# A change to a kernel

A Trainium2 kernel in raw Bass. Each change is traced through the code before it is run; then its result is given, and at the end why.

## The inputs

From the reference program:

~~~python
D_MODEL = 1024
BATCH = 1
SEQ = 256
DEPTH = 2
DEC_BATCH = 8
DEC_SEQ = 1
PAST_LEN = 1024
PAGE_SIZE = 128
BRANCH_W = D_MODEL // 2
HEAD_DIM = 64
ROPE_THETA = 500000.0
EPS = 1e-6
NEG = -1e30
FORCE = 1e9
Q_BLOCK = 128
HG_HEADS = 4
HG_K = BRANCH_W // HG_HEADS
HG_V = BRANCH_W // HG_HEADS
HG_CHUNK = 64
DSA_HEADS = BRANCH_W // HEAD_DIM
DSA_KV_HEADS = 2
IDX_HEADS = 8
IDX_DIM = 64
DSA_TOPK = 256
NSA_HEADS = BRANCH_W // HEAD_DIM
NSA_KV_HEADS = 2
CMP_BLOCK = 32
CMP_STRIDE = 16
CMP_HIDDEN = HEAD_DIM
SEL_BLOCK = 64
SEL_TOPN = 16
WINDOW = 512
DSA_KV_W = DSA_KV_HEADS * HEAD_DIM
NSA_KV_W = NSA_KV_HEADS * HEAD_DIM
IN_SPLITS = (
    HG_HEADS * HG_K, HG_HEADS * HG_K, HG_HEADS * HG_V, BRANCH_W,
    DSA_HEADS * HEAD_DIM, DSA_KV_W, DSA_KV_W, IDX_HEADS * IDX_DIM, IDX_DIM, IDX_HEADS, BRANCH_W,
    NSA_HEADS * HEAD_DIM, NSA_KV_W, NSA_KV_W, NSA_KV_W, NSA_KV_W, NSA_KV_W, NSA_KV_W, NSA_HEADS * 3, BRANCH_W,
    D_MODEL, D_MODEL, D_MODEL,
)
def setup_inputs(seed: int = 0) -> dict:
    key = jax.random.key(seed)
    ks = jax.random.split(key, 20)
    nrm = lambda k, shape, scale: scale * jax.random.normal(k, shape, jnp.float32)
    n_pages = PAST_LEN // PAGE_SIZE
    n_used = DEC_BATCH * n_pages
    n_phys = n_used + (n_used + 3) // 4
    page_table = jax.random.permutation(ks[2], n_phys)[:n_used].reshape(DEC_BATCH, n_pages).astype(jnp.int32)
    wc = min(WINDOW, PAST_LEN)
    return {
        'x_prompt': nrm(ks[0], (BATCH, SEQ, D_MODEL), 1.0),
        'x_sample': nrm(ks[1], (DEC_BATCH, DEC_SEQ, D_MODEL), 1.0),
        'cache_kv': nrm(ks[3], (DEPTH, n_phys, PAGE_SIZE, CACHE_W), 1.0),
        'page_table': page_table,
        'state_win': nrm(ks[4], (DEPTH, DEC_BATCH, wc, WIN_W), 1.0),
        'state_hgrn': nrm(ks[5], (DEPTH, DEC_BATCH, HG_HEADS, HG_K, HG_V), 0.3),
        'norm_g': 1.0 + nrm(ks[6], (DEPTH, D_MODEL), 0.02),
        'w_in': nrm(ks[7], (DEPTH, D_MODEL, IN_COLS), D_MODEL ** -0.5),
        'hgrn_lb_logits': nrm(ks[8], (DEPTH, HG_HEADS * HG_K), 0.5),
        'hgrn_onorm_g': 1.0 + nrm(ks[9], (DEPTH, HG_HEADS * HG_V), 0.02),
        'dsa_qk_norm_g': 1.0 + nrm(ks[10], (DEPTH, 2, HEAD_DIM), 0.02),
        'dsa_idx_k_norm_g': 1.0 + nrm(ks[11], (DEPTH, IDX_DIM), 0.02),
        'nsa_qk_norm_g': 1.0 + nrm(ks[12], (DEPTH, 4, HEAD_DIM), 0.02),
        'nsa_cmp_pe': nrm(ks[13], (DEPTH, 2, CMP_BLOCK, HEAD_DIM), 0.1),
        'nsa_cmp_w1': nrm(ks[14], (DEPTH, 2, CMP_BLOCK * HEAD_DIM, CMP_HIDDEN), (CMP_BLOCK * HEAD_DIM) ** -0.5),
        'nsa_cmp_b1': nrm(ks[15], (DEPTH, 2, CMP_HIDDEN), 0.01),
        'nsa_cmp_w2': nrm(ks[16], (DEPTH, 2, CMP_HIDDEN, HEAD_DIM), CMP_HIDDEN ** -0.5),
        'w_branch': nrm(ks[17], (DEPTH, 3, BRANCH_W, D_MODEL), BRANCH_W ** -0.5),
        'w_out': nrm(ks[18], (DEPTH, D_MODEL, D_MODEL), D_MODEL ** -0.5),
    }
def setup_inputs(seed=0):
    import zlib
    import numpy as np
    out = dict(_drawn_inputs(seed))
    spreads = {}
    factors = {'hgrn_onorm_g': 5.776,
     'dsa_qk_norm_g': 7.088,
     'dsa_idx_k_norm_g': 6.094,
     'nsa_qk_norm_g': 4.405,
     'nsa_cmp_pe': 5.228,
     'nsa_cmp_b1': 43.758}
    for name, (base, spread) in spreads.items():
        noise = np.random.default_rng([zlib.crc32(name.encode()), seed]).standard_normal(out[name].shape)
        drawn = base * np.exp(spread * noise) if base else spread * noise
        out[name] = jnp.asarray(drawn.astype(out[name].dtype))
    for name, factor in factors.items():
        out[name] = (out[name] * factor).astype(out[name].dtype)
    return out
~~~

## The kernel

This version passes the check below. Parts that the changes do not touch are left out, as marked.

~~~python
import numpy as np
import concourse.bass as bass
from concourse import mybir
from contextlib import ExitStack
F32 = mybir.dt.float32
I32 = mybir.dt.int32
ALU = mybir.AluOpType
ACT = mybir.ActivationFunctionType
AXX = mybir.AxisListType.X
D = 1024
LP = 256
NS = 8
LT = LP + NS
DEPTH = 2
PAST = 1024
# ... lines 16 to 18 left out
HD = 64
NH = 8
KD = D // 128
TOPK_P, TOPK_S = 64, 256
CB, CS = 32, 16
NCP = (LP - CB) // CS + 1
NCS = (PAST - CB) // CS + 1
SB = 64
NSEL = PAST // SB + 1
# ... lines 28 to 32 left out
ROWS = NS * NH
NU = NS * 4
ST = CS // 2
# ... lines 36 to 38 left out
NPAIR = NS // 2
# ... lines 40 to 45 left out
NZ = 28
# ... lines 47 to 49 left out
SLABS = [
# ... lines 51 to 63 left out
    ("hi1", [(C_HI + 256, 256)], [("V", "hv", 0, 256, 256), ("S", "hv", 0, 256, 0)]),
    ("g00", [(C_HG, 256)], [("Y", 0, 0, 128), ("Y", 1, 128, 128)]),
    ("g01", [(C_HG + 256, 256)], [("Y", 2, 0, 128), ("Y", 3, 128, 128)]),
    _pair("g10", C_DG, 4, 0, "Y"), _pair("g11", C_DG, 4, 1, "Y"),
    _pair("g20", C_NG, 8, 0, "Y"), _pair("g21", C_NG, 8, 1, "Y"),
]
PAIRS = ("iq", "dq", "nq", "g1", "g2")
# ... lines 71 to 78 stand in the diff
GATES = ["g00", "g01", "g10", "g11", "g20", "g21"]
GATE_JOBS = [(n, j) for n in GATES for j in range(2)]
GATE_SLABS = [(f"m{_a}{i}", "mix", _a, i) for _a in range(3) for i in range(4)]
GATE_SLABS += [(f"b{_a}{i}", "branch", _a, i) for _a in range(3) for i in range(2)]
NMIX = 3 * KD
# ... lines 84 to 98 left out
JOB_AT, LAST_JOB, NJOB = {}, {}, 0
# ... lines 100 to 187 left out
SMALL = {}
# ... lines 189 to 194 left out
def small_weights(norm_g, hgrn_lb_logits, hgrn_onorm_g, dsa_qk_norm_g, dsa_idx_k_norm_g, nsa_qk_norm_g, nsa_cmp_pe,
                  nsa_cmp_b1, nsa_cmp_w2):
    m = np.zeros((DEPTH, 128, NSMALL), np.float32)
    for l in range(DEPTH):
        c = {n: m[l, :, o:o + w] for n, (o, w) in SMALL.items()}
        c["gx"][:] = norm_g[l].reshape(KD, 128).T
        gains = np.concatenate([dsa_qk_norm_g[l], dsa_idx_k_norm_g[l][None], nsa_qk_norm_g[l]]).T
# ... lines 202 to 219 left out
K_CMP, K_DSA, K_SEL, NKEY = 0, 2 * ST * 2 * NPB8, 2 * ST * 2 * NPB8 + PAGE, 2 * ST * 2 * NPB8 + 2 * PAGE
PAGE_PARTS = {"keys": (0, 128, NKEY), "vals": (128 * NKEY, 128, 256), "index": (128 * (NKEY + 256), HD, PAGE)}
NPAGE = 128 * (NKEY + 256) + HD * PAGE
def page_blocks(cache_kv):
    n = cache_kv.shape[1]
    cmp = cache_kv[..., 320:576].reshape(DEPTH, n, NPB8, ST, 2, 2, 2, HD)
    cmp = cmp.transpose(0, 1, 4, 7, 5, 3, 2, 6).reshape(DEPTH, n, 128, K_DSA)
# ... lines 227 to 239 left out
def hybrid_step(nc, x_cols, pages_kv, page_table, state_win, win_k, win_v, state_hgrn, weights, small_w, cmp_w1,
                const, gate_rows, y_cols, z_keys, z_vals, p_hgrn, s_win, s_hgrn):
    ctx = ExitStack()
    with ctx:
# ... lines 244 to 268 left out
        gx, gains, lbl_in, gho, b1 = (small[:, SMALL[n][0]:sum(SMALL[n])] for n in ("gx", "gains", "lbl", "gho", "b1"))
# ... lines 270 to 278 left out
        epsb = sb("epsb", [128, 1])
# ... lines 280 to 293 left out
        Z = at(0, NZ, LT)
        vrow = at(7392, 3, 384)
        HVs, HK, od, dqk, FQ = at(11680, 128), at(11808, 128), at(11936, 128), at(12064, NS), at(12192, 4, ROWS)
        VD = at(18208, NS, 128)
        HSQ = at(26528, 4 * LT)
# ... lines 299 to 310 left out
        SQ = (at(18208, 5, LT), at(22168, 4, LT))
        T1 = at(19528, 5, LT)
        T2 = at(20848, 5, LT)
        S = at(14112, NS, 4, 128)
# ... lines 315 to 322 left out
        PT = (at(21280, 2, 512), at(16128, 2, 1024))
# ... lines 324 to 342 left out
        CV = at(25836, NS, 128)
        so = at(23312, 2, 512)
        o3 = at(26860, 4, 4, NS)
        PTc = at(26988, ROWS)
        sc4 = at(27052, 64)
        dr = at(27116, 64)
# ... lines 349 to 371 left out
        def K(name, rows=128):
            o, w = CONST[name]
            return cst[0:rows, o:o + w]
        ident, head_ones, ones = K("ident"), K("head_ones"), K("ones")
        lvl = K("levels").rearrange("p (l t) -> p l t", l=8).bitcast(I32)
        causal = K("causal")
        ps = ctx.enter_context(nc.psum_tensor("ps", [128, 8, 512], F32))
        all_steps = []
        class Steps:
            def __init__(self, name, steps, lead=0):
                self.sem, self.steps, self.done, self.lead = sem(name), list(steps), 0, lead
                self.n = len(self.steps)
                all_steps.append(self)
            def __call__(self, r, step):
                return r * self.n + (self.steps.index(step) + 1 + self.lead * self.n)
            def before(self, r, step):
                assert self.lead
                return r * self.n + (self.steps.index(step) + 1)
            def mark(self, step):
                assert self.steps[self.done % len(self.steps)] == step, (step, self.steps, self.done)
                self.done += 1
                return 1
# ... lines 394 to 409 left out
        proj_ready, proj_free = sem("proj_ready"), sem("proj_free")
        norm_a = Steps("norm_a", [f"sq {k}" for k in range(KD)] + ["rstd"])
        norm_v = Steps("norm_v", ["sum"] + [f"hT {k}" for k in range(KD)])
        xg_v = Steps("xg_v", [f"g {k}" for k in range(KD)])
        iq_v = Steps("iq_v", [f"q {n}" for n in range(4)])
        norm_p = Steps("norm_p", ["sum"])
        grp_a = Steps("grp_a", ["sq k", "rs k", "sq dq", "rs dq", "sq nq", "rs nq"])
        grp_p = Steps("grp_p", ["ss k", "ss dq", "ss nq"])
# ... lines 418 to 424 stand in the diff
        pidx_a = Steps("pidx_a", ["iw"] + [f"relu {h}" for h in range(NH)])
        pidx_v = Steps("pidx_v", [f"acc {h}" for h in range(NH)] + ["mask"])
        sidx_v = Steps("sidx_v", ["qf", "iwd", "iws", "new", "flat", "left out"])
        sidx_p = Steps("sidx_p", ["iwb", "flat"])
        sidx_a = Steps("sidx_a", ["new", "relu"])
        skey_p = Steps("skey_p", [f"dot {u}" for u in range(4)])
        LV = list(range(9))
        hg_a = Steps("hg_a", ["gates", "ln"] + [f"e {i}" for i in LV] + ["far", "o", "kfT", "kd", "sfin", "od", "odT", "sq", "ln ss", "rs"])
        hg_v = Steps("hg_v", ["f", "d 0"] + sum([[f"d {i + 1}"] * (i < 8) + [f"m {i}"]
                     + ([f"a {i - 1}"] if i else ["a diag"]) * (i <= 7) for i in LV], []) + ["fq", "vd", "dqk", "sn 0", "sn 1"])
        hg_p = Steps("hg_p", ["a diag"] + [f"a {i}" for i in range(8)] + ["o", "kfT", "kd", "sfin", "qk", "od", "kv 0", "odT", "kv 1", "ss"])
# ... lines 436 to 451 left out
        dc_p = Steps("dc_p", ["w 0", "w 1", "w 2", "w 3", "new", "s cmp", "t cmp", "imp", "group imp", "PT", "oT"])
        dc_v = Steps("dc_v", [f"sum {p}" for p in range(NPAIR)] + ["s cmp", "n cmp", "imp", "drop", "masked", "new p", "scaled", "ev"])
        dc_a = Steps("dc_a", ["hb 0"] + sum([[f"hid {p}", f"c {p}", f"hb {p + 1}"] for p in range(NPAIR - 2)], [])
# ... lines 455 to 462 left out
        halves = (slice(0, HD), slice(HD, 128))
        HEADS = (0, 4, 1, 5, 2, 6, 3, 7)
        eight = [slice(32 * h, 32 * h + NS) for h in range(4)]
        all4 = slice(0, 96 + NS)
# ... lines 467 to 497 left out
        def page_numbers(engine, odd, seqs=range(NS)):
# ... lines 499 to 509 left out
        def load_keys(engine, l, u, odd, pages, sequences=(0, 1)):
# ... lines 511 to 711 left out
        def _(pe):
# ... lines 713 to 719 left out
            def sum_squares(l):
                pe.wait_ge(norm_v.sem, norm_v(l, "sum"))
                pe.wait_ge(first_in, 16)
                mm(ps[:, 7, 0:LT], ones, SQX[:, 0, :], start=True, stop=True).then_inc(norm_p.sem, norm_p.mark("sum"))
            for l in range(DEPTH):
                def project(name, only=None):
                    slot, use, dmas = SLOT_AT[name]
                    v = slab_view(name)
                    if name != "iq1":
                        pe.wait_ge(slab_in[slot], (l * SLOT_DMAS[slot] + dmas) * 16)
                    jobs = SLAB_OF[name][2]
                    for j, job in enumerate(jobs):
                        if only not in (None, j):
                            continue
                        n = JOB_AT[name, j]
                        if n < 4:
                            if l:
                                pe.wait_ge(nx_v.sem, nx_v(l - 1, f"x {4 + n}"))
                            for k in range(KD):
                                if n == 2 and k % 4 == 0:
                                    pe.wait_ge(iq1_in[k // 4], l * 16 + 16)
                                if n == 2 and k == 4:
                                    sum_squares(l)
                                last = mm(ps[:, n, ranked], stationary(name, job, k), XG[:, k, ranked], start=(k == 0), stop=(k == KD - 1))
                            last.then_inc(proj_ready, 1)
                            continue
                        if n in (4, 5):
                            pe.wait_ge(iq_v.sem, iq_v(l, f"q {n - 4}"))
                        pe.wait_ge(proj_free, l * NJOB + (n + 1))
                        if is_T(job):
                            for k in range(KD):
                                if n == 4:
                                    pe.wait_ge(norm_v.sem, norm_v(l, f"hT {k}"))
                                last = mm(ps[0:job[3], n % 2, 0:LT], v[:, k, job[2]:job[2] + job[3]], hT[:, k, :], start=(k == 0), stop=(k == KD - 1))
                            last.then_inc(proj_ready, 1)
                        elif job[0] == "S":
                            heads = [slab_view(f"hi{i // 2}")[:, :, 128 * (i % 2):128 * (i % 2) + 128] for i in range(4)]
                            for k in range(KD):
                                for i in range(4):
                                    last = mm(ps[eight[i], n % 2, 0:128], hT[:, k, seq_cols], heads[i][:, k, :], start=(k == 0), stop=(k == KD - 1))
                            last.then_inc(proj_ready, 1)
                        else:
                            o, width = job[2], job[3]
                            for t in range(2):
                                for k in range(KD):
                                    last = mm(ps[:, n % 2, t * 256:t * 256 + width], hT[:, k, t * 128:t * 128 + 128],
                                              v[:, k, o:o + width], start=(k == 0), stop=(k == KD - 1))
                            last.then_inc(proj_ready, 1)
# ... lines 768 to 771 left out
                def seven(i):
                    slot, _, dmas = SLOT_AT[SEVEN[i]]
                    a11, a12, a21, a22 = blocks_of(i)
                    b11, b21, b22 = hT[:, 0:4, 0:HT], hT[:, 4:8, 0:HT], hT[:, 4:8, HT:LT]
                    a, b, c = banks_of(i)
                    s1, s2, s4 = (SS7[i % 2][:, x] for x in range(3))
                    pe.wait_ge(slab_in[slot], (l * SLOT_DMAS[slot] + dmas) * 16)
                    if i == 0:
                        pe.wait_ge(iq_v.sem, iq_v(l, "q 3"))
                    elif i == 1:
                        pe.wait_ge(proj_free, l * NJOB + JOB_AT["dkv", 1] + 1 + 2)
                    elif i < 4:
# ... lines 784 to 789 stand in the diff
                    product(a[:, 2], s2, TS7[:, 1]).then_inc(sv_p.sem, sv_p.mark(f"a {i}"))
                    if i in (4, 5):
# ... lines 792 to 797 stand in the diff
                    if i in (4, 5):
# ... lines 799 to 804 stand in the diff
                        if k % 2 == 0:
                            pe.wait_ge(iq_in[k // 2], l * 16 + 16)
                        pe.wait_ge(xg_v.sem, xg_v(l, f"g {k}"))
                        for n, job in enumerate(SLAB_OF["iq0"][2]):
                            if l and k == 0:
# ... lines 810 to 813 left out
                def group(step):
                    name = step[3:]
                    z, n, _, _ = GROUPS[name]
                    pe.wait_ge(grp_a.sem, grp_a(l, f"sq {name}"))
                    if name != "k":
                        pe.wait_ge(grp_a.sem, grp_a(l, f"rs {BEFORE[name]}"))
# ... lines 820 to 826 left out
                for name in FRONT[1:]:
# ... lines 828 to 830 left out
                    if name == "ss k":
                        pe.wait_ge(sv_v.sem, sv_v(l, "c 2"))
                    if name == "nq1":
                        pe.wait_ge(sv_v.sem, sv_v(l, "b 5"))
                    if name in SLAB_OF:
                        project(name)
                    else:
# ... lines 838 to 846 stand in the diff
                    n = 128 if t < 2 else NS
                    cols = slice(t * 128, t * 128 + n)
                    for i, z in enumerate((Z_DV, Z_NSV, Z_NWV)):
                        last = nc.tensor.transpose(ps[0:n, 2 + t, 128 * i:128 * i + 128], Z[:, z, cols], ident)
                last.then_inc(rows_p.sem, rows_p.mark("rows"))
                project("hq0", 1)
# ... lines 853 to 856 left out
                def dots(n):
# ... lines 858 to 860 left out
                    r, j, bank = halves[h // 4], h % 4, 4 + n % 2
# ... lines 862 to 898 left out
                last.then_inc(hg_p.sem, hg_p.mark("a diag"))
# ... lines 900 to 907 left out
                def level(i):
# ... lines 909 to 923 left out
                    last.then_inc(hg_p.sem, hg_p.mark(f"a {i}"))
                level(0)
                project("hi1", 1)
                gates = iter(GATE_JOBS)
                mixes = iter(range(NMIX))
                def arrived(name):
# ... lines 930 to 942 stand in the diff
                    pe.wait_ge(mx_a.sem, mx_a(l, f"m {n}"))
                pe.wait_ge(sidx_a.sem, sidx_a(l, "relu"))
                for q in range(4):
                    h2 = halves[q // 2]
                    last = mm(ps[eight[q], 7, 0:NQ], iwS[h2], RI[h2, (q % 2) * NQ:(q % 2) * NQ + NQ], start=True, stop=True)
# ... lines 948 to 954 left out
                pe.wait_ge(hg_a.sem, hg_a(l, "far"))
                pe.wait_ge(proj_free, l * NJOB + JOB_AT["hi1", 0] + 4)
# ... lines 957 to 961 left out
                last.then_inc(hg_p.sem, hg_p.mark("o"))
# ... lines 963 to 968 left out
                last.then_inc(hg_p.sem, hg_p.mark("kfT"))
                for h in range(4):
                    last = mm(ps[eight[h], 5, 0:128], kT[:, h, seq_cols], ident, start=True, stop=True)
                last.then_inc(hg_p.sem, hg_p.mark("kd"))
                project(*next(gates))
                pe.wait_ge(hg_a.sem, hg_a(l, "kfT"))
# ... lines 975 to 979 left out
                last.then_inc(hg_p.sem, hg_p.mark("sfin"))
                for h in range(4):
                    last = mm(ps[eight[h], 2, 0:NS], Zq[:, h, seq_cols], kT[:, h, seq_cols], start=True, stop=True)
                last.then_inc(hg_p.sem, hg_p.mark("qk"))
# ... lines 984 to 986 left out
                pe.wait_ge(hg_a.sem, hg_a(l, "kd"))
# ... lines 988 to 990 left out
                for h in range(4):
                    last = mm(ps[eight[h], 5, 128:256], dqk[eight[h], :], HVs[eight[h], :], start=False, stop=True)
                last.then_inc(hg_p.sem, hg_p.mark("od"))
                def outer(i):
                    for h in range(4):
                        last = mm(ps[:, (2, 3, 6, 7)[h], :], HK[eight[h], :], VD[eight[h], 4 * i:4 * i + 4, :], start=True, stop=True)
# ... lines 997 to 1005 stand in the diff
                for i in range(3):
                    last = mm(ps[:, (4, 5, 0)[i], 0:352], ones, HSQ[:, i * 352:(i + 1) * 352], start=True, stop=True)
                last.then_inc(hg_p.sem, hg_p.mark("ss"))
                def scores(a, t):
                    _, zq, zk = attn[a]
# ... lines 1011 to 1020 left out
                pe.wait_ge(hg_a.sem, hg_a(l, "ln ss"))
                pe.wait_ge(proj_free, l * NJOB + NJOB + 2)
# ... lines 1023 to 1124 left out
                def compress(u):
                    p, hf = u // 2, u % 2
                    if hf == 0 and p >= 2:
                        pe.wait_ge(dc_a.sem, dc_a(l, f"c {p - 2}"))
# ... lines 1129 to 1136 left out
                def compressed(p):
                    pe.wait_ge(dc_a.sem, dc_a(l, f"hid {p}"))
# ... lines 1139 to 1142 left out
                    last.then_inc(dc_p.sem, dc_p.mark(f"w {p}"))
# ... lines 1144 to 1159 left out
                pe.wait_ge(dc_a.sem, dc_a(l, "c 2"))
# ... lines 1161 to 1164 left out
                pe.wait_ge(dc_a.sem, dc_a(l, "scores"))
                for q in range(4):
                    last = mm(ps[0:ROWS, (0, 1, 2, 4)[q], 0:NQ], K("seq_rows")[eight[q]], dropped[eight[q], 0:NQ], start=True, stop=True)
                last.then_inc(dc_p.sem, dc_p.mark("new"))
                pe.wait_ge(dc_a.sem, dc_a(l, f"c {NPAIR - 1}"))
                for p in range(NPAIR):
                    for e in range(2):
                        last = mm(ps[quarter[e], 3, 0:NCS], queries_of(1, p + NPAIR * e), ckd[:, p + NPAIR * e, :], start=(p == 0), stop=(p == NPAIR - 1))
                last.then_inc(dc_p.sem, dc_p.mark("s cmp"))
# ... lines 1174 to 1189 stand in the diff
                for i in range(4):
                    nc.tensor.transpose(ps[:, 4, i * ROWS:(i + 1) * ROWS], SW[0:ROWS, i * 128:i * 128 + 128], ident[0:ROWS, 0:ROWS])
                nc.tensor.transpose(ps[0:NS, 4, 256:384], dr[:, 24:24 + NS], ident)
                nc.tensor.transpose(ps[0:NS, 4, 384:448], dr[0:ROWS, 32:32 + NS], ident[0:ROWS, 0:ROWS]).then_inc(dc_p.sem, dc_p.mark("PT"))
                mix(3)
                pe.wait_ge(dc_a.sem, dc_a(l, "PT"))
# ... lines 1196 to 1214 left out
                pe.wait_ge(dc_v.sem, dc_v(l, "scaled"))
# ... lines 1216 to 1218 left out
                last.then_inc(dc_p.sem, dc_p.mark("oT"))
                for a in range(3):
                    if a == 1:
                        pe.wait_ge(dc_v.sem, dc_v(l, "ev"))
# ... lines 1223 to 1249 left out
        def _(act):
            A = nc.scalar.activation
# ... lines 1252 to 1256 left out
            act.sem_inc(proj_free, 2)
            small_loads(nc.scalar, 0)
            act.wait_ge(init_done, 2)
            for l in range(DEPTH):
                A(spare[:, :], epsb[:, :], ACT.Ln)
                for k in range(KD):
# ... lines 1263 to 1266 left out
                    A(SQX[:, k, :], xT[:, k, :], ACT.Square).then_inc(norm_a.sem, norm_a.mark(f"sq {k}"))
                act.wait_ge(norm_p.sem, norm_p(l, "sum"))
                A(rstd, ps[:, 7, 0:LT], ACT.Ln, scale=1.0 / D, bias=epsb[:, :])
                act.drain()
                A(rstd, rstd, ACT.Exp, scale=-0.5).then_inc(norm_a.sem, norm_a.mark("rstd"))
                act.sem_inc(proj_free, 4)
                if l == 0:
                    act.wait_ge(lb_v, 1)
                    A(lbl[:, 0:DEPTH, :], lbl[:, 0:DEPTH, :], ACT.Exp).then_inc(lb_a, 1)
                def evacuate(name, only=None):
                    for j, job in enumerate(SLAB_OF[name][2]):
                        if only not in (None, j):
                            continue
                        n = JOB_AT[name, j]
                        act.wait_ge(proj_ready, l * NJOB + (n + 1))
                        src = ps[0:min(job[3], 128), n % 2, 0:LT]
                        if job[0] == "F":
                            copy(fT[:, job[1], :], src).then_inc(proj_free, 1)
                            continue
                        if job[0] == "S":
                            for i in range(4):
                                last = copy(HVs[eight[i], :], ps[eight[i], n % 2, 0:128])
                            last.then_inc(proj_free, 1)
                            continue
                        if name == "ikw":
                            b, i, _ = SQUARES[Z_IK]
                            for h in halves:
                                copy(Z[h, Z_IK, :], ps[0:HD, n % 2, 0:LT])
                                A(SQ[b][h, i, :], ps[0:HD, n % 2, 0:LT], ACT.Square)
                            copy(Z[0:56, Z_IW, :], ps[HD:120, n % 2, 0:LT]).then_inc(proj_free, 1)
                            continue
                        if job[0] == "Y":
                            copy(Y[:, job[1] // 4, job[1] % 4, :], src).then_inc(proj_free, 1)
                            continue
                        if job[1] in SQUARES and job[0] == "T":
                            b, i, group = SQUARES[job[1]]
                            copy(Z[:, job[1], :], src)
                            A(SQ[b][:, i, :], src, ACT.Square).then_inc(proj_free, 1)
                            if job[1] == (Z_NWK if group == "k" else GROUPS[group][0] + 3):
                                act.drain().then_inc(grp_a.sem, grp_a.mark(f"sq {group}"))
                            continue
                        if job[0] == "T":
                            A(Z[0:job[3], job[1], :], src, ACT.Silu if name[:2] == "hq" else ACT.Copy).then_inc(proj_free, 1)
                            continue
                        w, o = job[3], job[4]
                        copy(HV[:, :, o:o + w], ps[:, n % 2, :].rearrange("p (t c) -> p t c", t=2)[:, :, 0:w]).then_inc(proj_free, 1)
                def squares(i):
                    act.wait_ge(sv_v.sem, sv_v(l, f"c {i}"))
                    for job in SLAB_OF[SEVEN[i]][2]:
                        if job[1] in SQUARES:
                            b, c, group = SQUARES[job[1]]
                            A(SQ[b][:, c, :], Z[:, job[1], :], ACT.Square)
                            if job[1] == (Z_NWK if group == "k" else GROUPS[group][0] + 3):
                                act.drain().then_inc(grp_a.sem, grp_a.mark(f"sq {group}"))
# ... lines 1321 to 1330 stand in the diff
                    elif name in SLAB_OF:
# ... lines 1332 to 1346 stand in the diff
                    copy(vrow[0:n, t, :], ps[0:n, 2 + t, 0:384])
                act.drain().then_inc(rows_a.sem, rows_a.mark("rows"))
                evacuate("hq0", 1)
                act.wait_ge(pidx_p.sem, pidx_p(l, "iw"))
                copy(iwP, ps[:, 2, 0:2 * NH].rearrange("p (t h) -> p t h", t=2), IW_SCALE).then_inc(pidx_a.sem, pidx_a.mark("iw"))
# ... lines 1352 to 1355 left out
                def relus(n):
# ... lines 1357 to 1359 left out
                    A(RL[:, n % 2, :], ps[:, 4 + n % 2, 0:384], ACT.Relu).then_inc(pidx_a.sem, pidx_a.mark(f"relu {n}"))
# ... lines 1361 to 1368 left out
                act.drain().then_inc(hg_a.sem, hg_a.mark("gates"))
                act.wait_ge(hg_v.sem, hg_v(l, "f"))
                A(D_, fT[:, :, 0:LP], ACT.Ln).then_inc(hg_a.sem, hg_a.mark("ln"))
                evacuate("hi0")
                DE = (E_, D_)
                for i in range(2):
                    act.wait_ge(hg_v.sem, hg_v(l, f"d {i}"))
                    A(DE[i], DE[i], ACT.Exp).then_inc(hg_a.sem, hg_a.mark(f"e {i}"))
                evacuate("hi1", 0)
                act.wait_ge(skey_p.sem, skey_p(l, "dot 3"))
                A(RI, ps[:, 6, :], ACT.Relu).then_inc(sidx_a.sem, sidx_a.mark("relu"))
# ... lines 1380 to 1382 left out
                def take(bank, func=ACT.Copy):
                    n = next(mixes)
                    act.wait_ge(mx_p.sem, mx_p(l, f"m {n}"))
                    if n == 0:
                        act.wait_ge(rows_out, l * 32 + 32)
                    A(mix_at[n], ps[:, bank, 0:LT], func).then_inc(mx_a.sem, mx_a.mark(f"m {n}"))
                for i in range(2, 9):
                    act.wait_ge(hg_v.sem, hg_v(l, f"d {i}"))
                    A(DE[i % 2], DE[i % 2], ACT.Exp).then_inc(hg_a.sem, hg_a.mark(f"e {i}"))
                    evacuate(*next(gates))
                act.wait_ge(hg_p.sem, hg_p(l, "a 7"))
                copy(AT[:, 2, :, :], ps[:, 6, :].rearrange("p (h t) -> p h t", h=4)).then_inc(hg_a.sem, hg_a.mark("far"))
                evacuate(*next(gates))
                act.wait_ge(hg_p.sem, hg_p(l, "o"))
                for t in range(2):
                    last = copy(HO[:, :, t * 128:t * 128 + 128], ps[:, 6 + t, :].rearrange("p (h t) -> p h t", h=4))
                last.then_inc(hg_a.sem, hg_a.mark("o"))
                evacuate(*next(gates))
                act.wait_ge(hg_p.sem, hg_p(l, "kfT"))
                copy(M_[:, 1, :].rearrange("p (b c) -> p b c", b=2), ps[:, 2:4, :]).then_inc(hg_a.sem, hg_a.mark("kfT"))
                act.wait_ge(hg_p.sem, hg_p(l, "kd"))
                copy(HK[all4], ps[all4, 5, 0:128]).then_inc(hg_a.sem, hg_a.mark("kd"))
                evacuate(*next(gates))
                act.wait_ge(hg_p.sem, hg_p(l, "sfin"))
                copy(cb[:, :, 0:128], ps[:, 4, :].rearrange("p (h v) -> p h v", h=4)).then_inc(hg_a.sem, hg_a.mark("sfin"))
# ... lines 1408 to 1410 left out
                act.wait_ge(hg_p.sem, hg_p(l, "od"))
                copy(od[all4], ps[all4, 5, 128:256]).then_inc(hg_a.sem, hg_a.mark("od"))
                act.wait_ge(hg_p.sem, hg_p(l, "odT"))
                copy(HO[:, :, seq_cols], ps[:, 4, 0:128].rearrange("p (h s) -> p h s", h=4)[:, :, 0:NS]).then_inc(hg_a.sem, hg_a.mark("odT"))
                act.drain()
                A(HSQ, HO.rearrange("p h t -> p (h t)"), ACT.Square).then_inc(hg_a.sem, hg_a.mark("sq"))
                A(spare[:, :], epsb[:, :], ACT.Ln)
                take(1)
                act.wait_ge(hg_p.sem, hg_p(l, "ss"))
                hsq = HSQ.rearrange("p (i c) -> p i c", i=3)
                A(hsq[:, 0:2, :], ps[:, 4:6, 0:352], ACT.Ln, scale=1.0 / 128, bias=epsb[:, :])
                A(hsq[:, 2, :], ps[:, 0, 0:352], ACT.Ln, scale=1.0 / 128, bias=epsb[:, :]).then_inc(hg_a.sem, hg_a.mark("ln ss"))
                act.drain()
                A(HSQ, HSQ, ACT.Exp, scale=-0.5).then_inc(hg_a.sem, hg_a.mark("rs"))
# ... lines 1425 to 1455 left out
                act.wait_ge(cp_v.sem, cp_v(l, "sum"))
# ... lines 1457 to 1466 left out
                A(SC, SC, ACT.Exp).then_inc(cp_a.sem, cp_a.mark("e"))
# ... lines 1468 to 1483 left out
                def shift(p):
# ... lines 1485 to 1487 left out
                    copy(hb[hi], pair_blocks(p, lo)[:, :, 0:NCS, 1]).then_inc(dc_a.sem, dc_a.mark(f"hb {p}"))
                def hidden(p):
                    act.wait_ge(dc_v.sem, dc_v(l, f"sum {p}"))
# ... lines 1491 to 1493 left out
                    last.then_inc(dc_a.sem, dc_a.mark(f"hid {p}"))
                def take_compressed(p):
                    act.wait_ge(dc_p.sem, dc_p(l, f"w {p}"))
                    copy(ckd.rearrange("p (e q) n -> p q e n", e=2)[:, p], ps[:, 6 + p % 2, 0:2 * NCS].rearrange("p (e n) -> p e n", e=2))
                    copy(CV[0:NCS].rearrange("p (e q) n -> p q e n", e=2)[:, p], ps[0:NCS, 6 + p % 2, 128:384].rearrange("p (e n) -> p e n", e=2))\
                        .then_inc(dc_a.sem, dc_a.mark(f"c {p}"))
# ... lines 1500 to 1508 left out
                act.drain().then_inc(dc_a.sem, dc_a.mark("scores"))
# ... lines 1510 to 1512 left out
                act.wait_ge(dc_v.sem, dc_v(l, "s cmp"))
                A(sc4[0:ROWS, 0:NCS], sc4[0:ROWS, 0:NCS], ACT.Exp, bias=st[0:ROWS, 40:41], accum_out=sa[0:ROWS, 40:41])
                act.drain().then_inc(dc_a.sem, dc_a.mark("e cmp"))
                A(SW[0:ROWS, 0:WIN + 1], SW[0:ROWS, 0:WIN + 1], ACT.Exp, bias=st[0:ROWS, 44:45], accum_out=sa[0:ROWS, 44:45])
                act.drain().then_inc(dc_a.sem, dc_a.mark("e w"))
# ... lines 1518 to 1524 stand in the diff
                take(5)
                act.wait_ge(dc_p.sem, dc_p(l, "PT"))
                for i in range(2):
                    copy(PTd[:, 8 * i:8 * i + 8, :].rearrange("p i r -> p (i r)"), ps[:, 2 + 4 * i, :])
                copy(PTd[:, 16:20, :].rearrange("p i r -> p (i r)"), ps[:, 4, 0:256])
                copy(pn8, ps[0:NS, 4, 256:448])
                act.drain().then_inc(dc_a.sem, dc_a.mark("PT"))
# ... lines 1532 to 1542 left out
        def _(ve):
            TT, TS, STT, TC = nc.vector.tensor_tensor, nc.vector.tensor_scalar, nc.vector.scalar_tensor_tensor, nc.vector.tensor_copy
# ... lines 1545 to 1560 left out
            def square_added(l, k):
                ve.wait_ge(norm_a.sem, norm_a(l, f"sq {k}"))
                last = TT(SQX[:, 0, :], SQX[:, 0, :], SQX[:, k, :], ALU.add)
                if k == KD - 1:
                    last.then_inc(norm_v.sem, norm_v.mark("sum"))
# ... lines 1566 to 1587 left out
            for l in range(DEPTH):
                def scaled(n):
                    name, j = ("iq0", "iq1")[n // 2], n % 2
                    ve.wait_ge(proj_ready, l * NJOB + (n + 1))
                    TT(Z[:, SLAB_OF[name][2][j][1], ranked], ps[:, n, ranked], rstd[:, ranked], ALU.mult).then_inc(iq_v.sem, iq_v.mark(f"q {n}"))
# ... lines 1593 to 1596 left out
                for k in range(KD):
                    STT(hT[:, k, :], xT[:, k, :], gx[:, k:k + 1], rstd, ALU.mult, ALU.mult).then_inc(norm_v.sem, norm_v.mark(f"hT {k}"))
# ... lines 1599 to 1611 left out
                ve.drain().then_inc(sv_v.sem, sv_v.mark("T"))
                def sums_of(i):
                    slot, _, dmas = SLOT_AT[SEVEN[i]]
                    ve.wait_ge(slab_in[slot], (l * SLOT_DMAS[slot] + dmas) * 16)
                    if i >= 2:
                        ve.wait_ge(sv_p.sem, sv_p(l, f"b {i - 2}"))
                    a11, a12, a21, a22 = blocks_of(i)
                    x = SS7[i % 2]
                    TT(x[:, 0], a21, a22, ALU.add)
                    ve.drain()
                    TT(a21, a11, a21, ALU.subtract)
                    TT(x[:, 1], x[:, 0], a11, ALU.subtract)
                    ve.drain()
                    TT(x[:, 2], a12, x[:, 1], ALU.subtract)
                    ve.drain().then_inc(sv_v.sem, sv_v.mark(f"S {i}"))
                u2, u43 = U7[:, 0, :], U7[:, 1:3, :]
                def first_bank(i):
                    a, c11 = banks_of(i)[0], outputs_of(i)[0]
                    ve.wait_ge(sv_p.sem, sv_p(l, f"a {i}"))
                    TC(u2, a[:, 0])
                    ve.drain()
                    TT(c11, a[:, 1], u2, ALU.add)
                    ve.drain()
                    TT(u2, a[:, 2], u2, ALU.add)
                    ve.drain().then_inc(sv_v.sem, sv_v.mark(f"a {i}"))
                def second_bank(i):
                    b, (_, c12, _, c22) = banks_of(i)[1], outputs_of(i)
                    ve.wait_ge(sv_p.sem, sv_p(l, f"b {i}"))
                    TT(u43, b[:, 0:2], u2.unsqueeze(1).to_broadcast([128, 2, HT]), ALU.add)
                    ve.drain()
                    TT(c12, b[:, 2], u43[:, 0], ALU.add)
                    TT(c22, b[:, 0], u43[:, 1], ALU.add)
                    ve.drain().then_inc(sv_v.sem, sv_v.mark(f"b {i}"))
                def third_bank(i):
                    ve.wait_ge(sv_p.sem, sv_p(l, f"c {i}"))
                    TT(outputs_of(i)[2], banks_of(i)[2][:, 0], u43[:, 1], ALU.add)
                    ve.drain().then_inc(sv_v.sem, sv_v.mark(f"c {i}"))
                zq = Z[:, Z_IQ:Z_IQ + 4, ranked]
                turned, kept = T2[:, 0:4, ranked], T1[:, 0:4, ranked]
                def rotation(name, step):
                    z, n, _, cols = GROUPS[name]
                    x, turned, kept = Z[:, z:z + n, :], T2[:, 0:n, :], T1[:, 0:n, :]
                    ve.drain()
                    if step == 0:
# ... lines 1656 to 1662 stand in the diff
                        TT(kept, x, cosb(n), ALU.mult)
                    if step == 3:
                        TT(turned, turned, sinb(n), ALU.mult)
                    if step == 4:
                        TT(x, kept, turned, ALU.add).then_inc(grp_v.sem, grp_v.mark(f"zr {name}"))
                sums_of(0)
                sums_of(1)
                for i in range(4):
# ... lines 1671 to 1675 left out
                    if i == 1:
                        TT(turned, turned, sinb(4)[:, :, ranked], ALU.mult)
                        ve.drain()
                        TT(zq, kept, turned, ALU.add).then_inc(grp_v.sem, grp_v.mark("zr iq"))
# ... lines 1680 to 1685 left out
                rotation("k", 0)
                first_bank(5)
                rotation("k", 1)
                second_bank(5)
                third_bank(5)
                rotation("k", 2)
# ... lines 1692 to 1703 stand in the diff
                rest()
                ve.drain()
                qf = QF[:, :, :].rearrange("p a (s h) -> p a s h", s=NS)
                for g, h in enumerate(halves):
                    hh = slice(4 * g, 4 * g + 4)
                    TC(qf[0:HD, 0, :, hh], Z[h, Z_IQ:Z_IQ + 4, seq_cols].rearrange("p j s -> p s j"))
# ... lines 1710 to 1757 left out
                ve.wait_ge(hg_a.sem, hg_a(l, "gates"))
# ... lines 1759 to 1763 left out
                ve.wait_ge(hg_a.sem, hg_a(l, "ln"))
# ... lines 1765 to 1770 left out
                def decays(i):
# ... lines 1772 to 1782 left out
                    else:
                        b = cb.rearrange("p h (c t) -> p h c t", c=4)
                        o = d.rearrange("p h (c t) -> p h c t", c=4)
                        T = lambda c: tot[:, :, c:c + 1].to_broadcast([128, 4, 64])
# ... lines 1787 to 1964 left out
                ve.wait_ge(hg_a.sem, hg_a(l, "rs"))
                ve.wait_ge(rest_in, l * 16 + 16)
                rs = HSQ.rearrange("p (h t) -> p h t", h=4)
# ... lines 1968 to 1985 left out
                TT(hbias[:, :], hS[:, :, 16], b1, ALU.add).then_inc(cp_v.sem, cp_v.mark("sum"))
# ... lines 1987 to 2085 left out
                ve.wait_ge(dc_p.sem, dc_p(l, "imp"))
                d17 = dr[lo, 0:NSEL]
                TC(d17, ps[lo, 3, 0:NSEL]).then_inc(dc_v.sem, dc_v.mark("imp"))
# ... lines 2089 to 2203 left out
~~~

## The check

Each version is built for the chip and then run in the instruction-level simulator with its race detector on. The run must end, and the outputs must be finite and agree with the reference within bounds. A version can fail by a data race, a semaphore race, a deadlock, NaN or inf, wrong values, a read of memory that it has not written, or a refusal by the build. The simulator fills memory that was never written with NaN and refuses most reads of bytes that still belong to an earlier tile.

## Change 1, to the kernel above

~~~diff
--- before.py
+++ after.py
@@ -71,8 +71,8 @@
 GROUPS = {"iq": (Z_IQ, 4, False, None), "k": (Z_IK, 5, True, [2, 1, 4, 5, 6]),
           "dq": (Z_DQ, 4, True, [0] * 4), "nq": (Z_NQ, 4, True, [3] * 4)}
 FRONT = ["iq0", "iq1", "ikw", "dkv", "n1", "n2", "n3", "dq0", "ss k", "dq1", "nq0", "ss dq", "nq1"]
-SEVEN = ["n1", "n2", "n3", "dq0", "dq1", "nq0", "hf0"]
-BANKS7 = [(2, 3, 4), (0, 1, 7), (2, 3, 4), (0, 1, 7), (0, 1, 7), (0, 1, 7), (6, 7, 0)]
+SEVEN = ["n1", "n2", "n3", "dq0", "dq1", "nq0", "hf0", "hf1"]
+BANKS7 = [(2, 3, 4), (0, 1, 7), (2, 3, 4), (0, 1, 7), (0, 1, 7), (0, 1, 7), (6, 7, 0), (1, 6, 7)]
 BEFORE = {"k": "iq", "dq": "k", "nq": "dq"}
 SQUARES = {GROUPS[n][0] + i: (b, i, n) for n, b in (("k", 0), ("dq", 1), ("nq", 0)) for i in range(GROUPS[n][1])}
 BACK = ["hf0", "hf1", "hq0", "hq1", "hi0", "hi1"]
@@ -418,7 +418,7 @@
         grp_v = Steps("grp_v", ["zr iq", "zr k", "zr dq", "zr nq"])
         N7 = range(len(SEVEN))
         sv_p = Steps("sv_p", [f"{b} {i}" for i in N7 for b in "abc"])
-        sv_v = Steps("sv_v", ["T", "S 0", "S 1"] + sum([[f"a {i}", f"b {i}", f"c {i}"] + [f"S {i + 2}"] * (i < 4) + ["S 6"] * (i == 5) for i in N7], []))
+        sv_v = Steps("sv_v", ["T", "S 0", "S 1"] + sum([[f"a {i}", f"b {i}", f"c {i}"] + [f"S {i + 2}"] * (i < 4) + ["S 6", "S 7"] * (i == 5) for i in N7], []))
         rows_p = Steps("rows_p", ["rows"])
         rows_a = Steps("rows_a", ["rows"])
         pidx_p = Steps("pidx_p", ["iw"] + [f"dot {h}" for h in range(NH)])
@@ -784,6 +784,8 @@
                         pe.wait_ge(sv_v.sem, sv_v(l, f"c {i - 2}"))
                     elif i < 6:
                         pe.wait_ge(sv_v.sem, sv_v(l, f"a {i - 1}"))
+                    elif i == 7:
+                        pe.wait_ge(proj_free, l * NJOB + JOB_AT["nq1", 0] + 1 + 2)
                     product(a[:, 0], a11, b11)
                     product(a[:, 1], a12, b21)
                     pe.wait_ge(sv_v.sem, sv_v(l, f"S {i}"))
@@ -792,6 +794,8 @@
                         pe.wait_ge(sv_v.sem, sv_v(l, f"b {i - 1}"))
                     elif i == 6:
                         pe.wait_ge(sv_v.sem, sv_v(l, f"c {i - 1}"))
+                    elif i == 7:
+                        pe.wait_ge(sv_v.sem, sv_v(l, f"a {i - 1}"))
                     product(b[:, 0], s1, TS7[:, 0])
                     product(b[:, 1], a21, TS7[:, 2])
                     product(b[:, 2], s4, b22).then_inc(sv_p.sem, sv_p.mark(f"b {i}"))
@@ -799,6 +803,8 @@
                         pe.wait_ge(sv_v.sem, sv_v(l, f"c {i - 1}"))
                     elif i == 6:
                         pe.wait_ge(proj_free, l * NJOB + JOB_AT["nq1", 1] + 1 + 2)
+                    elif i == 7:
+                        pe.wait_ge(sv_v.sem, sv_v(l, f"b {i - 1}"))
                     product(c[:, 0], a22, TS7[:, 3]).then_inc(sv_p.sem, sv_p.mark(f"c {i}"))
                 def first_pair():
                     for k in range(KD):
@@ -838,9 +844,8 @@
                         group(name)
                 seven(6)
                 group("ss nq")
-                project("hf1", 0)
-                pe.wait_ge(sv_v.sem, sv_v(l, "c 6"))
-                project("hf1", 1)
+                seven(7)
+                pe.wait_ge(sv_v.sem, sv_v(l, "a 7"))
                 project("hq0", 0)
                 pe.wait_ge(grp_a.sem, grp_a(l, "rs nq"))
                 for t in range(3):
@@ -930,13 +935,15 @@
                     slot, use, dmas = SLOT_AT[name]
                     pe.wait_ge(slab_in[slot], (l * SLOT_DMAS[slot] + dmas) * 16)
                     return slab_view(name)
-                def mix(bank, after=None):
+                def mix(bank, after=None, between=None):
                     n = next(mixes)
                     if after is not None:
                         pe.wait_ge(mx_a.sem, mx_a(l, f"m {after}"))
                     a, d = n // KD, n % KD
                     v = arrived(f"m{a}{d // 2}")
                     for k in range(KD):
+                        if between and k == 2:
+                            between()
                         last = mm(ps[:, bank, 0:LT], v[:, k, (d % 2) * 128:(d % 2) * 128 + 128], hT[:, k, :], start=(k == 0), stop=(k == KD - 1))
                     last.then_inc(mx_p.sem, mx_p.mark(f"m {n}"))
                 def mixed(n):
@@ -997,9 +1004,10 @@
                     last.then_inc(hg_p.sem, hg_p.mark(f"kv {i}"))
                 pe.wait_ge(hg_v.sem, hg_v(l, "vd"))
                 outer(0)
-                pe.wait_ge(hg_a.sem, hg_a(l, "od"))
-                nc.tensor.transpose(ps[:, 4, all4], od[all4], ident[all4, all4]).then_inc(hg_p.sem, hg_p.mark("odT"))
-                mix(1)
+                def seq_outputs():
+                    pe.wait_ge(hg_a.sem, hg_a(l, "od"))
+                    nc.tensor.transpose(ps[:, 4, all4], od[all4], ident[all4, all4]).then_inc(hg_p.sem, hg_p.mark("odT"))
+                mix(1, between=seq_outputs)
                 pe.wait_ge(hg_v.sem, hg_v(l, "sn 0"))
                 outer(1)
                 pe.wait_ge(hg_a.sem, hg_a(l, "sq"))
@@ -1174,16 +1182,17 @@
                 mix(6, after=17)
                 pe.wait_ge(dc_v.sem, dc_v(l, "n cmp"))
                 nc.tensor.transpose(ps[0:NCS, 4, 0:ROWS], sc4[0:ROWS, 0:NCS], ident[0:ROWS, 0:ROWS]).then_inc(dc_p.sem, dc_p.mark("t cmp"))
-                pe.wait_ge(dc_a.sem, dc_a(l, "t cmp"))
-                mm(ps[halves[1], 3, 0:NSEL], PTc[0:NCS, :], K("cover", NCS), start=True, stop=True).then_inc(dc_p.sem, dc_p.mark("imp"))
-                for b in range(NS):
-                    mm(ps[eight[b % 4], 7, b // 4 * 128:b // 4 * 128 + 128], PTc[0:NCS, b * NH:(b + 1) * NH], CV[0:NCS, b, :], start=True, stop=True)
-                pe.wait_ge(dc_v.sem, dc_v(l, "imp"))
-                mm(ps[halves[1], 3, 0:NSEL], K("group_sum")[halves[1], :], dr[halves[1], 0:NSEL], start=True, stop=True)\
-                    .then_inc(dc_p.sem, dc_p.mark("group imp"))
-                mix(6, after=18)
+                def block_scores():
+                    pe.wait_ge(dc_a.sem, dc_a(l, "t cmp"))
+                    mm(ps[halves[1], 3, 0:NSEL], PTc[0:NCS, :], K("cover", NCS), start=True, stop=True).then_inc(dc_p.sem, dc_p.mark("imp"))
+                    for b in range(NS):
+                        mm(ps[eight[b % 4], 7, b // 4 * 128:b // 4 * 128 + 128], PTc[0:NCS, b * NH:(b + 1) * NH], CV[0:NCS, b, :], start=True, stop=True)
+                    pe.wait_ge(dc_v.sem, dc_v(l, "imp"))
+                    mm(ps[halves[1], 3, 0:NSEL], K("group_sum")[halves[1], :], dr[halves[1], 0:NSEL], start=True, stop=True)\
+                        .then_inc(dc_p.sem, dc_p.mark("group imp"))
+                mix(0, between=block_scores)
                 mix(5)
-                mixed(19)
+                mixed(18)
                 pe.wait_ge(dc_v.sem, dc_v(l, "new p"))
                 for i in range(8):
                     nc.tensor.transpose(ps[:, 2 + 4 * (i // 4), (i % 4) * 128:(i % 4) * 128 + 128], SS[:, i * 128:i * 128 + 128], ident)
@@ -1321,10 +1330,10 @@
                 def roots(name):
                     n = GROUPS[name][1]
                     act.wait_ge(grp_p.sem, grp_p(l, f"ss {name}"))
-                    act.wait_ge(grp_v.sem, grp_v(l, f"zr {BEFORE[name]}"))
-                    A(T1[:, 0:n, :], ps[:, 2:2 + n, 0:LT], ACT.Ln, bias=epsb[:, :])
+                    roots_ = SQ[SQUARES[GROUPS[name][0]][0]][:, 0:n, :]
+                    A(roots_, ps[:, 2:2 + n, 0:LT], ACT.Ln, bias=epsb[:, :])
                     act.drain()
-                    A(T1[:, 0:n, :], T1[:, 0:n, :], ACT.Exp, scale=-0.5).then_inc(grp_a.sem, grp_a.mark(f"rs {name}"))
+                    A(roots_, roots_, ACT.Exp, scale=-0.5).then_inc(grp_a.sem, grp_a.mark(f"rs {name}"))
                 for name in FRONT[2:]:
                     if name in SEVEN:
                         squares(SEVEN.index(name))
@@ -1332,15 +1341,12 @@
                         evacuate(name)
                     elif name[:2] == "ss":
                         roots(name[3:])
-                evacuate("hf1", 0)
                 roots("nq")
-                evacuate("hf1", 1)
-                evacuate("hq0", 0)
-                act.wait_ge(sv_v.sem, sv_v(l, "c 6"))
-                act.drain()
+                act.wait_ge(sv_v.sem, sv_v(l, "c 7"))
                 A(kT, fT, ACT.Sigmoid, scale=-1.0)
                 act.drain()
                 A(fT, fT, ACT.Sigmoid)
+                evacuate("hq0", 0)
                 act.wait_ge(rows_p.sem, rows_p(l, "rows"))
                 for t in range(3):
                     n = 128 if t < 2 else NS
@@ -1518,7 +1524,7 @@
                 take(6)
                 act.wait_ge(dc_p.sem, dc_p(l, "t cmp"))
                 copy(PTc[0:NCS, :], ps[0:NCS, 4, 0:ROWS]).then_inc(dc_a.sem, dc_a.mark("t cmp"))
-                take(6)
+                take(0)
                 act.wait_ge(dc_v.sem, dc_v(l, "masked"))
                 A(SS[:, 0:PAST + 1], SS[:, 0:PAST + 1], ACT.Exp, bias=st[:, 43:44], accum_out=sa[:, 43:44])
                 act.drain().then_inc(dc_a.sem, dc_a.mark("e"))
@@ -1656,7 +1662,7 @@
                         ve.wait_ge(grp_a.sem, grp_a(l, f"rs {name}"))
                         for i in range(n):
                             c = cols[i]
-                            STT(Z[:, z + i, :], Z[:, z + i, :], gains[:, c:c + 1], T1[:, i, :], ALU.mult, ALU.mult)
+                            STT(Z[:, z + i, :], Z[:, z + i, :], gains[:, c:c + 1], SQ[SQUARES[z][0]][:, i, :], ALU.mult, ALU.mult)
                     if step == 1:
                         nc.vector.stream_shuffle(turned, x, ROTATED)
                     if step == 2:
@@ -1692,12 +1698,18 @@
                 rotation("k", 3)
                 rotation("k", 4)
                 sums_of(6)
+                sums_of(7)
                 first_bank(6)
                 rotation("dq", 0)
                 second_bank(6)
                 third_bank(6)
-                for step in range(1, 5):
-                    rotation("dq", step)
+                rotation("dq", 1)
+                rotation("dq", 2)
+                first_bank(7)
+                rotation("dq", 3)
+                second_bank(7)
+                third_bank(7)
+                rotation("dq", 4)
                 rotation("nq", 0)
                 rotation("nq", 1)
                 ve.wait_ge(rows_a.sem, rows_a(l, "rows"))
~~~

### Trace

1. Hunks in order.
 - `SEVEN`/`BANKS7`: "hf1" becomes product 7 on banks (1, 6, 7).
 - `sv_v`: "S 7" is added after "S 6".
 - `seven(i)`: three waits are added for i == 7.
 - PE: `project("hf1", ...)` becomes `seven(7)` plus a wait on "a 7".
 - `mix` gains `between`, called at k == 2. The odT transpose moves inside `mix(1)`.
 - Block scores move inside a mix that goes from bank 6 to bank 0, and `mixed(19)` becomes `mixed(18)`.
 - ACT `roots`: the output moves from T1 to SQ and the `grp_v` wait goes. The hf1 evacuations go, the wait becomes "c 7", and hq0 job 0 is evacuated after the sigmoids.
 - `take(6)` becomes `take(0)`.
 - VectorE: rotation step 0 reads SQ, `sums_of(7)` and the three bank calls for 7 are added.

2. Step order of `sv_v`. The list gives ..., a 5, b 5, c 5, S 6, S 7, a 6, b 6, c 6, a 7, b 7, c 7. VectorE issues third_bank(5), sums_of(6), sums_of(7), first/second/third_bank(6), then first/second/third_bank(7). These agree, so `mark` does not assert. PE marks a, b, c in index order through 7.

3. Does sums_of(7) overwrite live data? It writes `SS7[1]`, last used by product 5. It waits for `sv_p` "b 5", attached to the product that reads s4, the last reader. Closed. `u2` and `u43` are rewritten only after third_bank(6), which ends in `ve.drain()`.

4. Banks of product 7. Product 6 holds banks 6, 7 and 0. Product 7 writes bank 1 after nq1 job 0 is evacuated, bank 6 after "a 6" (bank 6 read), and bank 7 after "b 6" (bank 7 read). The count `JOB_AT + 1 + 2` equals the initial 2 plus that job's increment. Product 6 waits for nq1 job 1 before bank 0, so nq1 job 0 is odd and sits in bank 1. hq0 job 0 is again in bank 1 and waits for "a 7". hq0 job 1 is in bank 0, and "c 6" precedes "a 7". "ss nq" uses banks 2 to 5. Each reuse has its wait.

5. Can this order deadlock? sums_of(7) waits only for the hf1 slab and "b 5". PE reaches a 7 after "ss nq", which needs nq1's squares and "rs dq". ACT's `roots("dq")` now needs only `grp_p`. VectorE's first_bank(7) comes after rotation dq 2, which needs "rs dq". No cycle is visible. The slab slot assignment is left out.

6. Roots in SQ. SQ[0] is 18208 to 19528, SQ[1] is 22168 to 23224, and T1 is 19528 to 20848. `roots("k")` writes SQ[0] after PE's "ss k" has read it. Can ACT's nq0 squares overwrite it before VectorE's rotation("k", 0)? `squares(5)` waits for "c 5", and rotation("k", 0) is issued before first_bank(5), whose drains end before that mark. Closed. dq uses SQ[1]. nq uses SQ[0] and VectorE waits for "rs nq". Shapes are 5 and 4 rows of 264, which fit. VD aliases SQ[0] at 18208; its writing line is left out, as are the addresses of kT and fT.

7. The removed ACT drain before kT stood after ACT's own fT copies. fT now has VectorE writes only, ending in the drain that marks "c 7". PE's bank 6 and 7 reuse after hq0 must follow "c 7". hq1 needs hq0 job 0 evacuated, which ACT issues after its "c 7" wait, so that path holds.

8. Block scores inside `mix(0)`. Mix 18 is bank 6, mix 19 bank 0, mix 20 bank 5. The transposes reuse bank 6, and `mixed(18)` covers it. Bank 0 last held "new" scores for q = 0. The old code already rewrites bank 4, the q = 3 part, after "n cmp", and the new mix is also after "n cmp". The lines reading bank 0 are left out. Inner matmuls go to banks 3 and 7, so the open group's written bits in bank 0 survive. ACT does take 18, then t cmp, then take 19, matching PE.

9. odT inside `mix(1)`. Before, PE did `pe.wait_ge(hg_a.sem, hg_a(l, "od"))`, the transpose, and then all eight k of the mix. Now k = 0 and k = 1 write bank 1 before that wait. The transpose uses bank 4, so the open group itself is safe. Who last owned bank 1?

10. Job numbers: nq1 is odd then even, as are hq0 and hq1. With nq1 at 7 and 8, hq0 is 9 and 10, and hq1 is 11 and 12. Taking hi0 as one job gives hi1 14 and 15, and twelve gates 16 to 27. The last bank 1 gate is 27. If hi0 had two jobs, job 27 would still be the last one in bank 1.

11. When is it evacuated? ACT's printed gate evacuations are seven in the level loop and one each after "far", "o" and "kd": ten, jobs 16 to 25. The other two must lie before `take(1)`, and the only gap is after "sfin" and before ACT's wait for "od". So ACT copies job 27 out of bank 1 after marking "sfin" and before marking "od".

12. What orders PE's k = 0 matmul after that copy? `project` for job 27 waits proj_free 28, meaning job 25 evacuated. The next printed waits are "kd", marked before job 25's evacuation, and `hg_v` "vd", a VectorE step. `arrived` waits for a weight slab, and `mix` has no `after`. The wait for all gates, `l * NJOB + NJOB + 2`, comes only after "ss". The "od" wait was what covered bank 1, and it now stands behind two matmuls, the first with start=True. Lines 984 to 986 and 988 to 990 are left out. No printed line closes this.

13. The Trainium skill's PSUM page says a TensorE write and a ScalarE read of one bank and quadrant at once collide, and that guarding is by bank. Engine queues give no order between PE and ACT. If the copy is late it would also read the mix's partial sum.

14. Weighing: product 7, the SQ roots and the bank 0 mix close on printed waits, apart from omitted aliases and readers. The early half of `mix(1)` against the evacuation of the last bank 1 gate lacks an ordering in the printed code. The forecast is a data race on PSUM bank 1, with doubt because an omitted wait could close it.

Verdict before the run: it fails with a data race (chance of passing: 42 in 100).

### Result

The version failed with a data race.

~~~text
PsumBankConflict: PSUM bank conflict (core 0): PE WRITE(ps) and the earlier Activation READ(ps) both use PSUM bank 1, partitions 0-31, and nothing orders them: the earlier instruction is Activation instruction #93 and engine PE is only synchronized with Activation instructions through #92.
Prior Instruction I-7244 : ACT Activation wait:S[proj_ready]>=26 out=[dt.float32@Y_set+2376:[[3168, 128], [1, 264]]] in=[dt.float32@ps_set+512:[[4096, 128], [1, 264]], 0, 1, 0] func=ActivationFunctionType.Copy  update:S[proj_free]++1
Current Instruction I-3835 :  PE Matmult wait:S[slab_in2]>=128 out=[dt.float32@ps_set+512:[[4096, 128], [1, 264]]] in=[dt.float32@hT_set:[[2112, 128], [1, 264]], dt.float32@slab_set+4096:[[6144, 128], [1, 128]]] start_tensor_calc=True stop_tensor_calc=False tile_size=(128, 128) tile_position=(0, 0) 
~~~

## Trying a fix

Step 12 found it, but `proj_ready` >= 26 names job 25, not 27. Y offset 2376 is 9 x 264, row 9: likely ("g20", 1). PE's start matmul of mix 0 must wait for that copy: `proj_free` 25 + 1 + 2; waiting for later gates might deadlock.

~~~diff
--- before.py
+++ after.py
@@ -1008,4 +1008,5 @@
                     pe.wait_ge(hg_a.sem, hg_a(l, "od"))
                     nc.tensor.transpose(ps[:, 4, all4], od[all4], ident[all4, all4]).then_inc(hg_p.sem, hg_p.mark("odT"))
+                pe.wait_ge(proj_free, l * NJOB + JOB_AT["g20", 1] + 1 + 2)
                 mix(1, between=seq_outputs)
                 pe.wait_ge(hg_v.sem, hg_v(l, "sn 0"))
~~~

Activation increments `proj_free` on the very copy that reads bank 1, so PE's first matmul of mix 0 now follows it, while "od" still guards the transpose. Activation issues that copy before "sfin", so no cycle should arise. The number rests on left-out job numbering. The run stopped at this conflict, so aliases of SQ or readers of bank 0 could still hide a second fault. Passing is more likely than not. Chance of passing: 77 in 100.

The patched version passed the check.

The run confirms that the `proj_free` wait orders the bank 1 copy ahead of mix 0 without deadlock; the patched version was not run on a chip. It cures the fault. `JOB_AT["g20", 1]` was inferred from left-out numbering; passing shows that its count reaches that copy, not that it is the smallest that would. All of change 1 stays, and the mix's first two matmuls keep their place ahead of the "od" wait.

## Why change 1 failed

The rule comes from the PSUM page of the Trainium skill: TensorE and ScalarE accesses to one bank and quadrant must be ordered. Before the change the "od" wait stood ahead of the whole mix; ACT marks "od" later in its own queue than the gate copy, so that wait covered bank 1 as well as the transpose's input.

A chip could be harmed too. The skill page says colliding reads return wrong data with error 1004. Whether the two overlap in time was not run.

The trace in hindsight. Steps 9 and 12 decided it: the "od" wait covered bank 1 and ended up behind two matmuls.

Step 10's numbering is not refuted: row 9 fits a tenth gate with the gates starting at 16. What the message refutes is that a job 27 was projected ahead of this mix, since its `proj_free` wait of 28 would have ordered job 25's copy.

Step 11 is false in "copies job 27 out of bank 1 after marking "sfin" and before marking "od"". A job 27 that PE has not projected before the mix cannot be copied before "od". Its "The other two must lie before `take(1)`" falls with it for job 27, because no line is left out between ACT's wait for "od" and `take(1)`. The copy at fault is likely the printed one right after "kd".

Step 12's "`project` for job 27 waits proj_free 28" is right as arithmetic, but that wait does not stand ahead of the mix. The step is false in using it to take job 25 as ordered. Step 14 is false in "the last bank 1 gate", since the message names the copy of job 25, and in "early half", since two of the eight matmuls stand ahead of the wait.

The first result settles the doubt about the omitted PE lines: none orders this pair. The patched version keeps product 7, the SQ roots and the block scores inside `mix(0)`, and it passed, so the check found no fault in steps 4, 6 and 8's subjects.

To carry over. When a wait is moved behind other instructions, here into the middle of an accumulation group, list every bank and buffer that the wait covered, and check that each instruction now ahead of it whose read or write of one of them conflicts with the other engine's access is ordered in another way.
